# A change to a kernel

A Trainium2 kernel in raw Bass. Each change is traced through the code before it is run; then its result is given, and at the end why.

## The inputs

From the reference program:

~~~python
D_MODEL = 1024
BATCH = 1
SEQ = 512
DEPTH = 1
CHUNK = 64
N_META = 16
PAD_FRONT = (-N_META) % CHUNK
CONV_DIM = D_MODEL
CONV_WIDTH = 31
M_HEADS = 4
M_DV = D_MODEL // M_HEADS
M_DK = M_DV // 2
M_DIM = M_HEADS * M_DV
QK_SCALE = M_DK ** -0.5
N_EXPERTS = 32
TOP_K = 4
D_FF = D_MODEL
SWIGLU_ALPHA = 1.702
SWIGLU_LIMIT = 7.0
MOE_BLOCK = 128
NORM_EPS = 1e-5
NEG_GATE = -1.0e4
GLU_OFF = 0
Q_OFF = GLU_OFF + 2 * CONV_DIM
K_OFF = Q_OFF + M_HEADS * M_DK
V_OFF = K_OFF + M_HEADS * M_DK
I_OFF = V_OFF + M_DIM
F_OFF = I_OFF + M_HEADS
O_OFF = F_OFF + M_HEADS
GC_OFF = O_OFF + M_DIM
GM_OFF = GC_OFF + D_MODEL
N_IN = GM_OFF + D_MODEL
kernel_name = 'hybrid_conformer_mlstm_moe_block'
_drawn_inputs = setup_inputs
def setup_inputs(seed: int = 0) -> dict:
    key = jax.random.key(seed)
    ks = jax.random.split(key, 24)
    D = D_MODEL
    nrm = jax.random.normal
    b_in = 0.02 * nrm(ks[4], (DEPTH, N_IN), jnp.float32)
    b_in = b_in.at[:, F_OFF:O_OFF].add(jnp.linspace(3.0, 6.0, M_HEADS))
    return {
        'x': nrm(ks[0], (BATCH, SEQ, D), jnp.float32),
        'meta_tokens': nrm(ks[1], (N_META, D), jnp.float32),
        'norm_mix_g': 1.0 + 0.02 * nrm(ks[2], (DEPTH, D), jnp.float32),
        'w_in': nrm(ks[3], (DEPTH, D, N_IN), jnp.float32) * D ** -0.5,
        'b_in': b_in,
        'conv_dw_w': nrm(ks[5], (DEPTH, CONV_WIDTH, CONV_DIM), jnp.float32) * CONV_WIDTH ** -0.5,
        'conv_dw_b': 0.02 * nrm(ks[6], (DEPTH, CONV_DIM), jnp.float32),
        'conv_ln_g': 1.0 + 0.02 * nrm(ks[7], (DEPTH, CONV_DIM), jnp.float32),
        'conv_ln_b': 0.02 * nrm(ks[8], (DEPTH, CONV_DIM), jnp.float32),
        'conv_pw_w': nrm(ks[9], (DEPTH, CONV_DIM, D), jnp.float32) * CONV_DIM ** -0.5,
        'conv_pw_b': 0.02 * nrm(ks[10], (DEPTH, D), jnp.float32),
        'mlstm_norm_g': 1.0 + 0.02 * nrm(ks[11], (DEPTH, M_DIM), jnp.float32),
        'mlstm_out_w': nrm(ks[12], (DEPTH, M_DIM, D), jnp.float32) * M_DIM ** -0.5,
        'w_out': nrm(ks[13], (DEPTH, D, D), jnp.float32) * D ** -0.5,
        'norm_ffn_g': 1.0 + 0.02 * nrm(ks[14], (DEPTH, D), jnp.float32),
        'router_w': nrm(ks[15], (DEPTH, D, N_EXPERTS), jnp.float32) * D ** -0.5,
        'router_b': 0.01 * nrm(ks[16], (DEPTH, N_EXPERTS), jnp.float32),
        'expert_w1': nrm(ks[17], (DEPTH, N_EXPERTS, D, 2 * D_FF), jnp.float32) * D ** -0.5,
        'expert_b1': 0.02 * nrm(ks[18], (DEPTH, N_EXPERTS, 2 * D_FF), jnp.float32),
        'expert_w2': nrm(ks[19], (DEPTH, N_EXPERTS, D_FF, D), jnp.float32) * D_FF ** -0.5,
        'expert_b2': 0.02 * nrm(ks[20], (DEPTH, N_EXPERTS, D), jnp.float32),
        'final_norm_g': 1.0 + 0.02 * nrm(ks[21], (D,), jnp.float32),
    }
def setup_inputs(seed=0):
    import zlib
    import numpy as np
    out = dict(_drawn_inputs(seed))
    spreads = {}
    factors = {'expert_b1': 5.495, 'expert_b2': 6.268, 'final_norm_g': 2.746}
    for name, (base, spread) in spreads.items():
        noise = np.random.default_rng([zlib.crc32(name.encode()), seed]).standard_normal(out[name].shape)
        drawn = base * np.exp(spread * noise) if base else spread * noise
        out[name] = jnp.asarray(drawn.astype(out[name].dtype))
    for name, factor in factors.items():
        out[name] = (out[name] * factor).astype(out[name].dtype)
    return out
~~~

## The kernel

This version passes the check below. Parts that the changes do not touch are left out, as marked.

~~~python
import concourse.bass as bass
from concourse import mybir
from contextlib import ExitStack
import numpy as np
F32 = mybir.dt.float32
F32R = mybir.dt.float32r
BF16 = mybir.dt.bfloat16
I32 = mybir.dt.int32
U32 = mybir.dt.uint32
ACT = mybir.ActivationFunctionType
ALU = mybir.AluOpType
AX = mybir.AxisListType
P = 128
D = 1024
SEQ = 512
META = 16
NT = META + SEQ
HALF = NT // 2
KT = D // P
TT = SEQ // P
# ... lines 21 to 23 left out
VW = DV + 1
CHUNKS = TT + 1
CONV_W = 31
# ... lines 27 to 32 left out
NE = 32
TOPK = 4
DFF = D
# ... lines 36 to 56 left out
SLOTS = 96
TG = SLOTS // 32
CG = 4
# ... lines 60 to 62 left out
RING = 12
W1C = KT
LATE = 3
RC = DFF * 2
# ... lines 67 to 73 left out
def hybrid_block(nc, x, meta_tokens, norm_mix_g, w_in, b_in, conv_dw_w, conv_dw_b, conv_ln_g, conv_ln_b,
                 conv_pw_w, conv_pw_b, mlstm_norm_g, mlstm_out_w, w_out, norm_ffn_g, router_w, router_b,
                 expert_w1, expert_b1, expert_w2, expert_b2, final_norm_g, out):
    ctx = ExitStack()
    with ctx:
# ... lines 79 to 83 left out
        def at(name, shape, dt, offset):
            return nc.alloc_sbuf_tensor_at(name, shape, dt, offset=offset).ap()
# ... lines 86 to 106 left out
        ring_end = top[0]
# ... lines 108 to 116 left out
        taps, _ = take("taps", [P, KT, CONV_W])
        vec, _ = take("vec", [P, VEC_ROWS])
        small, _ = take("small", [P, 64])
        assert top[0] <= limit, (top[0], limit)
        h_buf = (h_tok, probs[:, :, 0:DV])
        x_sb = at("x_sb", [P, TT, D], F32, gates_at)
        g_bc = at("g_bc", [P, D], F32, gates_at + chan)
        meta_sb = at("meta_sb", [META, D], F32, gates_at + chan + size([P, D]))
        square_out = at("square_out", [P, D], F32, gates_at + chan + 2 * size([P, D]))
        vec_rows = at("vec_rows", [VEC_ROWS, P], F32, conv_at)
        tap_rows = at("tap_rows", [CONV_W, D], F32, conv_at + size([P, P]))
        wif = at("wif", [P, KT, P], F32, v_at)
        wif_hi = at("wif_hi", [P, KT, P], F32R, v_at + size([P, KT, P]))
        wif_lo = at("wif_lo", [P, KT, P], F32R, v_at + 2 * size([P, KT, P]))
        rows_at, row = v_at + 3 * size([P, KT, P]), size([HEADS, NT])
        i_row = at("i_row", [HEADS, NT], F32, rows_at)
        f_row = at("f_row", [HEADS, NT], F32, rows_at + row)
        t_row = at("t_row", [HEADS, NT], F32, rows_at + 2 * row)
        keep_row = at("keep_row", [HEADS, NT], F32, q_at)
        b_row = at("b_row", [HEADS, NT], F32, q_at + row)
        e_row = at("e_row", [HEADS, NT], F32, q_at + 2 * row)
        sg = at("sg", [P, 2, HALF], F32, probs_at)
        EVEN, ODD = 6, 7
        vb_bc = at("vb_bc", [P, D], F32, probs_at + size([P, D]))
        gate_rows = at("gate_rows", [P, NT], F32, state_at)
        m_row = at("m_row", [HEADS, NT], F32, state_at + row)
        inter_row = at("inter_row", [HEADS, NT], F32, state_at + 2 * row)
        squares = at("squares", [P, KT, SEQ], F32, gates_at + 2 * chan)
        channel_sum = at("channel_sum", [P, SEQ], F32, h_tok_at + size([P, SEQ]))
        square_total = at("square_total", [P, SEQ], F32, h_tok_at + size([P, SEQ]))
        silu_hi = at("silu_hi", [P, KT, SEQ], F32R, u_hi_at)
        silu_lo = at("silu_lo", [P, KT, SEQ], F32R, conv_at)
        h_hi = at("h_hi", [P, KT, SEQ], F32R, u_lo_at)
        h_lo = at("h_lo", [P, KT, SEQ], F32R, gates_at + chan)
        mix_hi = at("mix_hi", [P, KT, SEQ], F32R, u_hi_at)
        mix_lo = at("mix_lo", [P, KT, SEQ], F32R, gates_at)
# ... lines 153 to 159 stand in the diff
        def under_ring(name, shape, dt=F32):
            off = low[0]
            low[0] += size(shape, dt)
            assert low[0] <= ring_end - chunk * RING
            return at(name, shape, dt, off)
        gf_bc = under_ring("gf_bc", [P, D])
        w_router, _ = take("w_router", [P, KT, NE])
        logits, _ = take("logits", [P, TT, NE])
        assert top[0] <= limit, (top[0], limit)
        rb_bc = under_ring("rb_bc", [P, NE])
        best = under_ring("best", [P, TT, 8])
        best_idx = under_ring("best_idx", [P, TT, 8], U32)
        gate_w = under_ring("gate_w", [P, TT, TOPK])
        expert_f = under_ring("expert_f", [P, TT, TOPK])
        gate_sum = under_ring("gate_sum", [P, TT])
        n_passes = under_ring("n_passes", [P, 1], I32)
        count_max = under_ring("count_max", [P, 1])
        over = under_ring("over", [P, 8])
        carrier = under_ring("carrier", [1, 2 + TG])
        ffn_at = [stage_at]
        def in_stage(name, shape, dt=F32):
            off = ffn_at[0]
            ffn_at[0] += size(shape, dt)
            return at(name, shape, dt, off)
        u2 = in_stage("u2", [P, TT, D])
        assert ffn_at[0] <= stage_at + 2 * size([P, KT, GRP])
        last_g = at("last_g", [P, D], F32, ffn_at[0])
        one_hot = in_stage("one_hot", [P, TT, TOPK, NE])
        picked = in_stage("picked", [P, TT, TOPK, NE])
        mask = in_stage("mask", [P, TT, NE], BF16)
        place = in_stage("place", [P, TT, TOPK])
        passes_left = in_stage("passes_left", [P, TT * TOPK])
        gate_now = in_stage("gate_now", [P, TT, TOPK])
        gate_pick = in_stage("gate_pick", [P, TT, TOPK])
        gate_last = in_stage("gate_last", [P, TT])
# ... lines 195 to 203 left out
        row_of = in_stage("row_of", [P, TG, PASSES * NE + 1], I32)
        token_now = in_stage("token_now", [SLOTS, 1], I32)
        row_now = in_stage("row_now", [P, TG], I32)
# ... lines 207 to 211 left out
        hid = in_stage("hid", [P, TG, 2 * GRP])
        sig = in_stage("sig", [P, TG, GRP])
        act_v = in_stage("act_v", [P, TG, GRP])
        actT = in_stage("actT", [P, TG, KT, 32])
        y_out = in_stage("y_out", [P, TG, GRP])
# ... lines 217 to 223 left out
        assert ffn_at[0] <= gates_at + chan
        tile_size = TOPK * size([P, D])
        y_in = [at(f"y_in{i}", [P, TOPK, D], F32, stage_at if i == TT - 1 else ring_end - tile_size * (TT - 1 - i)) for i in range(TT)]
        y_last = at("y_last", [P, TT, D], F32, ring_end - tile_size * TT)
        empty_row, _ = take("empty_row", [P, GRP])
        assert top[0] <= limit, (top[0], limit)
        Y_ROWS = SEQ * TOPK * CG
        EMPTIED = (Y_ROWS + SEQ * CG) // (P * KT)
        u2_dram = nc.dram_tensor("u2_rows", [SEQ, D], F32).ap()
        y_dram = nc.dram_tensor("y_rows", [Y_ROWS + SEQ * CG, GRP], F32).ap()
# ... lines 234 to 246 left out
        h_rstd = small[:, 46:50]
# ... lines 248 to 278 left out
        gf_in, router_in, u2_made, u2_stored = sem("gf_in"), sem("router_in"), sem("u2_made"), [sem(f"u2_stored{i}") for i in range(TT)]
# ... lines 280 to 282 left out
        ring_in = [sem(f"ring_in{c}") for c in range(RING)]
        ring_used = [sem(f"ring_used{c}") for c in range(RING)]
# ... lines 285 to 296 left out
        def w_source(stage_pair, s, j):
# ... lines 298 to 304 left out
            return m.rearrange("(k p) n -> p k n", p=P)[:, :, bass.ds(j * step + (b0 if s else a0), GRP)]
# ... lines 306 to 310 left out
        IDX = 3 + TG
        ORDER = [TT] + list(range(TT))
# ... lines 313 to 316 left out
        def _(sp):
# ... lines 318 to 320 left out
                        sp.wait_ge(w_lo_made[s], n)
                    sp.dma_start(stage[:, s], source(s)).then_inc(w_in_sem[s], 16)
            def load_glu(n, first=False):
                for s in range(2):
                    if not first:
                        sp.wait_ge(w_lo_made[s], n)
                    for part, off in enumerate((0, GATE_OFF)):
                        cols = win[:, :, bass.ds(n * GRP + (off + P * s), P)]
                        sp.dma_start(stage[:, s, :, P * part:P * (part + 1)], cols).then_inc(w_in_sem[s], 16)
            win = w_in[0].rearrange("(k p) n -> p k n", p=P)
            xt = x[0].rearrange("(i p) d -> i p d", p=P)
            sp.dma_start(meta_sb, meta_tokens).then_inc(meta_in, 16)
            for i in range(TT):
                sp.dma_start(x_sb[:, i], xt[i]).then_inc(x_in[i], 16)
            load_glu(0, first=True)
            b2 = b_in[0]
            rows = [(B_A, b2[0:V_OFF], V_OFF // P), (B_SIG, b2[GC_OFF:GC_OFF + D], KT), (B_SIG + KT, b2[O_OFF:O_OFF + D], KT),
                    (B_SIG + 2 * KT, b2[GM_OFF:GM_OFF + D], KT), (LN_G, conv_ln_g[0], KT), (LN_B, conv_ln_b[0], KT),
                    (PW_B, conv_pw_b[0], KT), (MN_G, mlstm_norm_g[0], KT), (DW_B, conv_dw_b[0], KT)]
            for r, src, n in rows:
                sp.dma_start(vec_rows[r:r + n], src.rearrange("(r c) -> r c", c=P)).then_inc(vecs_in, 16)
            sp.dma_start(tap_rows, conv_dw_w[0]).then_inc(vecs_in, 16)
            with nc.allow_non_contiguous_dma(reason="8 biases"):
                for r, off in ((0, I_OFF), (F_ROW, F_OFF)):
                    sp.dma_start(if_bias[r:r + HEADS], b2[off:off + HEADS].rearrange("(r c) -> r c", c=1)).then_inc(vecs_in, 16)
            sp.dma_start(vb_bc, b_in[:, V_OFF:V_OFF + D].to_broadcast([P, D])).then_inc(vb_in, 16)
            with sp.Fori(1, 4) as j:
                load_glu(j)
            for stage_pair in (QK_PAIR, V_PAIR):
                for j in range(2):
                    load_pair(stage_pair + j, lambda s: w_source(stage_pair, s, j))
            for g, off in enumerate(SIG_OFFS):
                for j in range(2):
                    load_pair(SIG_PAIR + 2 * g + j, lambda s: win[:, :, off + (2 * j + s) * GRP:off + (2 * j + s + 1) * GRP])
            for stage_pair in (PW_PAIR, OW_PAIR):
                for j in range(2):
# ... lines 357 to 382 stand in the diff
                sp.wait_ge(u2_made, i + 1)
                sp.dma_start(u2_dram[P * i:P * (i + 1)], u2[:, i]).then_inc(u2_stored[i], 16)
            sp.wait_ge(moe_consts, 1)
            sp.dma_start(table.rearrange("(q i e) o -> i q (e o)", i=SLOTS, e=NE),
                         no_code.rearrange("i (q e) -> i q e", e=NE)).then_inc(table_set, 16)
            sp.wait_ge(mm_done, pair_tick(WO_PAIR + 1, 8))
            for m in range(PARTS):
                sp.dma_start(bias_rest[NE * m:NE * (m + 1), 0:2 * D], expert_b1[0]).then_inc(bias_in, 16)
                sp.dma_start(bias_rest[NE * m:NE * (m + 1), 2 * D:3 * D], expert_b2[0]).then_inc(bias_in, 16)
            sp.wait_ge(table_written, 16 * TT * TOPK)
            by_slot = table.rearrange("(q i e) o -> i q (e o)", i=SLOTS, e=NE)
            sp.dma_start(token_of[:, 0:PASSES * NE].rearrange("i (q e) -> i q e", e=NE), by_slot).then_inc(table_in, 16)
            for g in range(CG):
                for t in range(TG):
                    sp.dma_start(row_of[32 * g:32 * (g + 1), t, 0:PASSES * NE].rearrange("i (q e) -> i q e", e=NE),
# ... lines 398 to 405 stand in the diff
                    load_chunk(e, c)
            results = y_dram[0:Y_ROWS].rearrange("(i p r) n -> i p (r n)", i=TT, p=P)
            def load_results(q):
                n = q * NE + (NE - 1)
# ... lines 410 to 417 stand in the diff
            load_results(0)
            sp.wait_ge(passes_made, 1)
            passes = sp.value_load(n_passes[0:1, 0:1], min_val=1, max_val=PASSES)
            with sp.If(passes > 1):
                with sp.Fori(1, passes) as q:
                    with sp.Fori(0, NE) as e:
                        sp.wait_ge(summed, q * TT)
                        load_block(q * NE + e, e)
                    load_results(q)
            sp.wait_ge(y_stored, passes * (16 * TG * NE))
            last_rows = y_dram[Y_ROWS:Y_ROWS + SEQ * CG].rearrange("(i p r) n -> i p (r n)", i=TT, p=P)
            for i in range(TT):
                sp.dma_start(y_last[:, i], last_rows[i]).then_inc(y_loaded[TT], 16)
            for i in range(TT):
                sp.wait_ge(out_made, i + 1)
                sp.dma_start(out[0, P * i:P * (i + 1), :], h_res[:, i]).then_inc(stored, 16)
            sp.wait_ge(stored, 16 * TT)
        @block.gpsimd
        def _(pool):
            steps = [0]
            def chain(ins):
                steps[0] += 1
                ins.then_inc(pool_step, 1)
                pool.wait_ge(pool_step, steps[0])
            pool.sem_inc(head_out, 1)
            pool.sem_inc(y_made, 1)
            nc.gpsimd.memset(minus_half, -0.5).then_inc(mm_done, PAIR_TICKS)
            nc.gpsimd.memset(wif, 0.0).then_inc(ifw_zeroed, 1)
            nc.gpsimd.memset(ident, 0.0)
            chain(nc.gpsimd.memset(maskpos, 0.0))
            nc.gpsimd.affine_select(out=ident, in_=ident, compare_op=ALU.not_equal, fill=1.0, base=0,
                                    pattern=[[-1, P]], channel_multiplier=1).then_inc(consts_made, 1)
            nc.gpsimd.affine_select(out=maskpos, in_=maskpos, compare_op=ALU.is_ge, fill=MASKED, base=0,
                                    pattern=[[1, P]], channel_multiplier=-1).then_inc(consts_made, 1)
            nc.gpsimd.memset(mean_w, 1.0 / D).then_inc(consts_made, 1)
# ... lines 453 to 461 left out
            def rstd(rows, sums, to, n, done=None):
                chain(nc.gpsimd.tensor_scalar(to, sums, 1.0 / n, EPS, ALU.mult, ALU.add))
# ... lines 464 to 488 left out
            for t in range(KT):
                pool.wait_ge(sig_out, OG + t + 1)
                og = gates[:, OG + t]
                nc.gpsimd.tensor_scalar(og, og, vec[:, MN_G + t:MN_G + t + 1], None, ALU.mult).then_inc(og_made, 1)
            split_pair(PW_PAIR)
            for i in range(TT):
                pool.wait_ge(h_squared, HEADS * (i + 1))
                rstd(P, head_square, head_rstd, DV)
                nc.gpsimd.tensor_tensor(head_scale, head_rstd, den_inv, ALU.mult).then_inc(h_scaled, 1)
            with pool.Fori(PW_PAIR + 1, WO_PAIR + 2) as n:
                split_pair(n)
            def ffn_norm(i):
                pool.wait_ge(squared, CHUNKS + i + 1)
                rstd(P, h_square[:, i:i + 1], h_rstd[:, i:i + 1], D, rstd_made)
# ... lines 503 to 509 left out
            for g in range(CG):
# ... lines 511 to 528 left out
            for m in range(TT * TOPK):
                pool.wait_ge(dest_made, m // TOPK + 1)
                pool.indirect_dma_start(out=table, out_offset=bass.IndirectOffsetOnAxis(ap=dest[:, m:m + 1], axis=0),
# ... lines 532 to 535 left out
            def gather(n, copied):
                nc.gpsimd.tensor_copy(token_now, token_of[:, bass.ds(n, 1)]).then_inc(idx_step, 1)
                pool.wait_ge(idx_step, copied)
                carry_wait(0)
                pool.indirect_dma_start(out=xs, out_offset=None, in_=u2_dram,
                                        in_offset=bass.IndirectOffsetOnAxis(ap=token_now, axis=0),
# ... lines 542 to 545 left out
            last_row = pool.to_reg(Y_ROWS + SEQ * CG - 1)
# ... lines 547 to 550 left out
            with pool.Fori(0, passes) as q:
                with pool.Fori(0, NE) as e:
                    n = q * NE + e
                    nc.gpsimd.tensor_copy(row_now, row_of[:, :, bass.ds(n, 1)].rearrange("p t o -> p (t o)")).then_inc(idx_step, 1)
                    pool.wait_ge(xs_used, n + 2)
                    gather(n + 2, n * IDX + 4)
                    for t in range(TG):
                        pool.wait_ge(y_made, n * TG + (t + 2))
                        carry_wait(1 + t)
                        pool.indirect_dma_start(out=y_dram, out_offset=bass.IndirectOffsetOnAxis(ap=row_now[:, t:t + 1], axis=0),
                                                in_=y_out[:, t], in_offset=None, bounds_check=last_row,
                                                oob_is_err=False).then_inc(y_stored, 16)
                    pool.wait_ge(y_stored, (n + 1) * (16 * TG))
# ... lines 564 to 575 left out
        def _(act):
# ... lines 577 to 586 left out
            for m, i in enumerate(ORDER):
                n = P if i < TT else META
                act.wait_ge(x_in[i] if i < TT else meta_in, 16)
                src = x_sb[:, i] if i < TT else meta_sb
                if m:
                    act.wait_ge(squared, m)
                nc.scalar.activation(square_out[0:n], src, ACT.Square, accum_out=square_sum[0:n, i:i + 1]).then_inc(squared, 1)
            for j, (i, h) in enumerate(PARTS_OF_U):
# ... lines 595 to 597 left out
                dst, src = (u_hi[:, 4 * h:4 * h + 4, META + P * i:META + P * (i + 1)], banks[:, j % 8].rearrange("p (k t) -> p k t", t=P)) \
                    if i < TT else (u_hi[:, :, 0:META], banks[:, j % 8, 0:KT * META].rearrange("p (k t) -> p k t", t=META))
                nc.scalar.activation(dst, src, ACT.Copy).then_inc(u_hi_made, 1)
# ... lines 601 to 672 left out
            def sigmoid_pair(j):
                n = SIG_PAIR + j
                for s in range(2):
                    for c in range(GT):
                        act.wait_ge(mm_done, pair_tick(n, (5 + 3 * c) if s else 1 + c))
                        t = 2 * s + c
                        nc.scalar.activation(gates[:, bass.ds(4 * j + t, 1), :], banks[:, 4 + c:5 + c], ACT.Sigmoid,
                                             bias=vec[:, bass.ds(4 * j + (B_SIG + t), 1)]).then_inc(sig_out, 1)
# ... lines 681 to 683 left out
            def head_exp(h):
                act.wait_ge(e_made, TT * (h + 1))
                nc.scalar.activation(probs[:, bass.ds(h, 1)], probs[:, bass.ds(h, 1)], ACT.Exp, scale=-1.0).then_inc(d_made, 1)
# ... lines 687 to 752 left out
            for i in range(TT):
                act.wait_ge(wo_out, TT + i + 1)
                nc.scalar.activation(u2[:, i], h_res[:, i], ACT.Square, accum_out=h_square[:, i:i + 1]).then_inc(squared, 1)
# ... lines 756 to 772 left out
            def pick_rows(e):
                nc.scalar.activation(row_pick, expert_row[:, bass.ds(e, 1)].to_broadcast([PARTS * NE, 32]), ACT.Copy).then_inc(bias_made, 1)
# ... lines 775 to 778 left out
            with act.Fori(0, passes) as q:
                with act.Fori(0, NE) as e:
# ... lines 781 to 786 left out
                    def sigmoid(t):
                        act.wait_ge(glu_made, n * TG + (t + 1))
                        nc.scalar.activation(sig[:, t], hid[:, t, 0:GRP], ACT.Sigmoid, scale=ALPHA).then_inc(sig_made, 1)
                    for t in range(TG):
# ... lines 791 to 795 left out
            for i in range(TT):
                act.wait_ge(summed, passes * TT + (i + 1))
                nc.scalar.activation(y_in[i][:, 0], h_res[:, i], ACT.Square, accum_out=f_square[:, i:i + 1]).then_inc(squared, 1)
        @block.tensor
        def _(pe):
# ... lines 801 to 808 left out
            def channel_tile(s, c, src, dst, span, ticks=None):
                hi, lo = src
# ... lines 811 to 881 left out
            def token_tile(s, src, dst, span, ticks=None):
                hi, lo = src
# ... lines 884 to 1044 left out
            pe.wait_ge(router_in, 32)
            pe.wait_ge(wo_out, TT)
            def row_transposes(i):
                pe.wait_ge(u2_made, i + 1)
                for f in range(2):
                    if i >= 2:
                        pe.wait_ge(u2T_made, 2 * (i - 2) + f + 1)
                    for k in range(4):
                        col = P * (4 * f + k)
                        last = nc.tensor.transpose(banks[:, 4 * (1 - i % 2) + f, P * k:P * (k + 1)], u2[:, i, col:col + P], ident)
# ... lines 1055 to 1068 left out
            def first_rows(m, i):
                pe.wait_ge(in_slot_made, i + 1)
                for k in range(4):
                    col = P * (4 * m + k)
                    last = nc.tensor.matmul(banks[:, X_BANKS[m], SLOTS * k:SLOTS * (k + 1)], u2[:, i, col:col + P], in_slot[:, i],
                                            start=False, stop=i == TT - 1 and k == 3)
                if i == TT - 1:
                    last.then_inc(rows_mm if m == 0 else xs_used, 1)
            row_transposes(0)
            for i in range(TT):
                if i + 1 < TT:
                    row_transposes(i + 1)
                pe.wait_ge(u2T_made, 2 * (i + 1))
                if i >= 2:
                    pe.wait_ge(mask_made, i - 1)
                for k in range(KT):
                    last = nc.tensor.matmul(banks[:, 6 + i % 2, 0:NE], u2T[:, i % 2, k], w_router[:, k], start=k == 0, stop=k == KT - 1)
                last.then_inc(logits_mm, 1)
                if i:
                    places(i - 1)
                if i == 1:
                    no_rows(0)
                elif i:
                    first_rows(0, i - 2)
            places(TT - 1)
            no_rows(1)
            first_rows(1, 0)
            first_rows(1, 1)
            first_rows(0, TT - 2)
            first_rows(0, TT - 1)
            places(TT)
            for i in range(TT - 2, TT):
                first_rows(1, i)
            def x_transposes(n):
                pe.wait_ge(xs_in, n * 16)
                for k in range(KT):
                    last = nc.tensor.transpose(banks[:, k // 4, SLOTS * (k % 4):SLOTS * (k % 4 + 1)], xs[:, P * k:P * (k + 1)],
                                               ident[0:SLOTS, 0:SLOTS])
                last.then_inc(xs_used, 1)
            pe.wait_ge(passes_made, 1)
            passes = pe.value_load(n_passes[0:1, 0:1], min_val=1, max_val=PASSES)
            with pe.Fori(0, passes) as q:
                with pe.Fori(0, NE) as e:
# ... lines 1112 to 1132 stand in the diff
                                    banks[32 * g:32 * (g + 1), 3].rearrange("p (c j) -> p c j", j=64), row_pick,
                                    bias_parts[:, 0:2 * D].rearrange("p (c g j) -> p g c j", g=CG, j=64)[:, g],
                                    start=True, stop=True, tile_position=(0, 32 * g))
                            last.then_inc(bias_mm, 1)
                            for g in range(CG):
                                last = nc.tensor.matmul(banks[32 * g:32 * (g + 1), 4, 0:GRP], row_pick,
# ... lines 1139 to 1151 stand in the diff
                        pe.wait_ge(actT_made, n * TG + (t + 1))
                        for k in range(KT):
                            if t == 0 and k % 2 == 0:
                                pe.wait_ge(ring_in[W1C + k // 2], (n + 1) * 16)
                            for g in range(CG):
                                last = nc.tensor.matmul(banks[32 * g:32 * (g + 1), 3 + t, 0:GRP], actT[:, t, k],
                                                        w2_ring[k // 2][:, k % 2, GRP * g:GRP * (g + 1)],
                                                        start=k == 0, stop=k == KT - 1, tile_position=(0, 32 * g))
                            if t == TG - 1 and k % 2 == 1 and k < KT - 1:
                                last.then_inc(ring_used[W1C + k // 2], 1)
                        last.then_inc(y_mm, 1)
                    second(0)
                    pe.wait_ge(actT_made, n * TG + 2)
                    x_transposes(n + 1)
                    second(1)
                    second(2)
        def scale_out(dve, i):
            if i == 0:
                dve.wait_ge(last_g_in, 16)
            dve.wait_ge(rstd_made, CHUNKS + TT + i + 1)
            nc.vector.scalar_tensor_tensor(out=h_res[:, i], in0=h_res[:, i], scalar=f_rstd[:, i:i + 1], in1=last_g,
                                           op0=ALU.mult, op1=ALU.mult).then_inc(out_made, 1)
        @block.vector
        def _(dve):
            steps = [0]
            def chain(ins):
                steps[0] += 1
                ins.then_inc(dve_step, 1)
                dve.wait_ge(dve_step, steps[0])
            dve.wait_ge(g_in, 16)
            def scaled_rows(n, i):
                dve.wait_ge(rstd_made, n + 1)
                rows, m = (x_sb[:, i], P) if i < TT else (meta_sb, META)
                nc.vector.scalar_tensor_tensor(out=rows, in0=rows, scalar=row_rstd[0:m, i:i + 1], in1=g_bc[0:m],
                                               op0=ALU.mult, op1=ALU.mult).then_inc(scaled, 1)
            def low_part(j):
                dve.wait_ge(u_hi_made, j + 1)
                i, h = PARTS_OF_U[j]
                if i < TT:
                    span = (slice(None), slice(4 * h, 4 * h + 4), slice(META + P * i, META + P * (i + 1)))
                    src = banks[:, j % 8].rearrange("p (k t) -> p k t", t=P)
                else:
                    span = (slice(None), slice(None), slice(0, META))
                    src = banks[:, j % 8, 0:KT * META].rearrange("p (k t) -> p k t", t=META)
                nc.vector.tensor_tensor(u_lo[span], src, u_hi[span].bitcast(F32), ALU.subtract).then_inc(u_lo_made, 1)
# ... lines 1197 to 1204 left out
            def forget_sizes():
                dve.wait_ge(if_rows, 4)
                nc.vector.scalar_tensor_tensor(out=t_row, in0=f_row, scalar=-1.0, in1=f_row, op0=ALU.mult, op1=ALU.max).then_inc(abs_f, 1)
            def gate_scans():
                dve.wait_ge(softplus, 1)
                chain(nc.vector.scalar_tensor_tensor(out=f_row, in0=f_row, scalar=0.0, in1=t_row, op0=ALU.min, op1=ALU.subtract))
                chain(nc.vector.tensor_tensor_scan(b_row, keep_row, f_row, 0.0, ALU.mult, ALU.add))
# ... lines 1212 to 1219 left out
                chain(nc.vector.tensor_scalar(minus_m_end, m_row[:, META - 1::P], -1.0, None, ALU.mult))
                nc.vector.tensor_tensor(b_row, b_row, m_row, ALU.add).then_inc(m_rows, 1)
            conv_at_step = [0]
            def conv_on(count):
                for step in range(conv_at_step[0], conv_at_step[0] + count):
                    ct, w = divmod(step, CONV_STEPS)
                    even, odd, src = banks[:, EVEN], banks[:, ODD], conv_in[:, ct, min(w, CONV_W - 1):min(w, CONV_W - 1) + SEQ]
# ... lines 1227 to 1230 left out
                    if w == 0:
                        dve.wait_ge(glu_out, 2 * ct + 2)
                        nc.vector.tensor_scalar(even, src, taps[:, ct, 0:1], vec[:, DW_B + ct:DW_B + ct + 1],
                                                ALU.mult, ALU.add).then_inc(conv_step, 1)
                    elif w == 1:
                        nc.vector.tensor_scalar(odd, src, taps[:, ct, 1:2], None, ALU.mult).then_inc(conv_step, 1)
                    elif w < CONV_W:
                        acc = odd if w % 2 else even
                        to = conv[:, ct] if w == CONV_W - 2 else acc
                        nc.vector.scalar_tensor_tensor(out=to, in0=src, scalar=taps[:, ct, w:w + 1], in1=acc,
                                                       op0=ALU.mult, op1=ALU.add).then_inc(conv_step, 1)
# ... lines 1242 to 1246 left out
            for unit in range(2 * KT):
                ct, h = unit // 2, unit % 2
                dve.wait_ge(glu_sig, unit + 1)
                nc.vector.scalar_tensor_tensor(out=conv_in[:, ct, PADL + HALF * h:PADL + HALF * (h + 1)],
                                               in0=banks[:, 2 * slot_of(unit), 0:HALF], scalar=vec[:, ct:ct + 1], in1=sg[:, h],
                                               op0=ALU.add, op1=ALU.mult).then_inc(glu_out, 1)
# ... lines 1253 to 1275 left out
            def head_probs(h):
                one = bass.ds(h, 1)
# ... lines 1278 to 1283 left out
                nc.vector.tensor_tensor(q_sb[:, one], q_sb[:, one], banks[:, 2:3], ALU.mult)
                dve.wait_ge(d_made, h + 1)
                nc.vector.tensor_tensor(probs[:, one], probs[:, one], banks[:, 3:4], ALU.mult).then_inc(head_out, 1)
# ... lines 1287 to 1300 left out
            for k in range(KT):
                nc.vector.tensor_tensor(conv[:, k], conv[:, k], banks[:, 0], ALU.mult).then_inc(normed, 1)
            def update_state(c):
                for h in range(HEADS):
                    dve.wait_ge(outer_mm, HEADS * c + h + 1)
                    src = banks[:, 2 + h % 2, 0:VW]
                    if c == 0:
                        nc.vector.tensor_copy(state[:, h], src).then_inc(state_out, 1)
                    else:
                        dve.wait_ge(h_mm, HEADS * (c - 1) + h + 1)
                        nc.vector.scalar_tensor_tensor(out=state[:, h], in0=state[:, h], scalar=decay[:, h, c - 1:c], in1=src,
                                                       op0=ALU.mult, op1=ALU.add).then_inc(state_out, 1)
            def gated(i):
                dve.wait_ge(og_made, KT)
                for f in range(2):
                    dve.wait_ge(ht_mm, 2 * i + f + 1)
                    og = gates[:, OG + 4 * f:OG + 4 * f + 4, P * i:P * (i + 1)]
                    nc.vector.tensor_tensor(og, og, banks[:, f].rearrange("p (d t) -> p d t", t=P), ALU.mult).then_inc(ht_gated, 1)
# ... lines 1319 to 1330 left out
            for i in range(TT):
# ... lines 1332 to 1335 left out
                chain(nc.vector.scalar_tensor_tensor(out=den_inv, in0=den, scalar=-1.0, in1=cols[:, i + 1, FLOOR_ROW:FLOOR_ROW + HEADS],
                                                     op0=ALU.mult, op1=ALU.max))
# ... lines 1338 to 1340 left out
                if i >= 2:
                    dve.wait_ge(ht_mm, 2 * (i - 1))
                nc.vector.tensor_copy(h_buf[i % 2], banks[:, 4:8, 0:DV]).then_inc(h_taken, 1)
                if i + 1 < TT:
                    update_state(i + 1)
                if i:
                    gated(i - 1)
                if i >= 2:
                    split_rest(i - 2)
                if i:
                    silu_rests(i)
            split_rest(TT - 2)
            gated(TT - 1)
            split_rest(TT - 1)
            for j in range(2):
                for t in range(4):
                    dve.wait_ge(mm_done, pair_tick(PW_PAIR + j, (1 + t) if t < 2 else 3 * t - 1))
                    g = gates[:, GC + 4 * j + t]
                    nc.vector.scalar_tensor_tensor(out=g, in0=banks[:, PW_BANKS[t]], scalar=vec[:, PW_B + 4 * j + t:PW_B + 4 * j + t + 1],
                                                   in1=g, op0=ALU.add, op1=ALU.mult).then_inc(pw_out, 1)
            for j in range(2):
                for t in range(4):
                    n = 4 * j + t
                    dve.wait_ge(mm_done, pair_tick(OW_PAIR + j, (1 + t) if t < 2 else 3 * t - 1))
                    g, m = gates[:, GC + n], gates[:, GM + n]
                    nc.vector.tensor_tensor(m, m, banks[:, OW_BANKS[j][t]], ALU.mult).then_inc(ow_out, 1)
                    dve.wait_ge(ow_out, n + 1)
                    nc.vector.tensor_tensor(g, g, m, ALU.add).then_inc(mixed, 1)
                    dve.wait_ge(mix_hi_made, n + 1)
                    nc.vector.tensor_tensor(mix_lo[:, n], g, mix_hi[:, n].bitcast(F32), ALU.subtract).then_inc(mix_lo_made, 1)
            dve.wait_ge(res_in, 16)
            for j in range(2):
                for i in range(TT):
                    dve.wait_ge(mm_done, pair_tick(WO_PAIR + j, 3 + i if i < TT - 1 else 8))
                    r = h_res[:, i, 512 * j:512 * (j + 1)]
                    nc.vector.tensor_tensor(r, r, banks[:, 4 * (1 - j) + i], ALU.add).then_inc(wo_out, 1)
# ... lines 1377 to 1384 stand in the diff
                dve.wait_ge(logits_mm, i + 1)
                chain(nc.vector.tensor_tensor(logits[:, i], banks[:, 6 + i % 2, 0:NE], rb_bc, ALU.add))
                chain(nc.vector.max(best[:, i], logits[:, i]))
                chain(nc.vector.max_index(best_idx[:, i], best[:, i], logits[:, i]))
                chain(nc.vector.tensor_copy(expert_f[:, i], best_idx[:, i, 0:TOPK]))
                chain(nc.vector.tensor_tensor(one_hot[:, i], expert_id.unsqueeze(1).to_broadcast([P, TOPK, NE]),
                                              expert_f[:, i].unsqueeze(2).to_broadcast([P, TOPK, NE]), ALU.is_equal))
                with nc.allow_low_precision(reason="ones and zeros"):
                    nc.vector.tensor_reduce(mask[:, i], one_hot[:, i].rearrange("p k e -> p e k"), axis=AX.X, op=ALU.add).then_inc(mask_made, 1)
            def find_slots(i):
                dve.wait_ge(place_mm, i + 1)
                nc.vector.scalar_tensor_tensor(out=in_slot[:, i], in0=slot_no, scalar=banks[:, 2, 0:1],
                                               in1=mask[:, i, 0:1].to_broadcast([P, SLOTS]), op0=ALU.is_equal,
                                               op1=ALU.mult).then_inc(in_slot_made, 1)
                chain(nc.vector.tensor_tensor(picked[:, i], one_hot[:, i], banks[:, 2, 0:NE].unsqueeze(1).to_broadcast([P, TOPK, NE]),
                                              ALU.mult))
                chain(nc.vector.tensor_reduce(place[:, i], picked[:, i], axis=AX.X, op=ALU.add))
                nc.vector.scalar_tensor_tensor(out=dest[:, TOPK * i:TOPK * (i + 1)], in0=place[:, i], scalar=float(NE), in1=expert_f[:, i],
                                               op0=ALU.mult, op1=ALU.add).then_inc(dest_made, 1)
            for i in range(TT):
                choose(i)
                if i:
                    find_slots(i - 1)
            find_slots(TT - 1)
            nc.vector.tensor_tensor(gate_w, best[:, :, 0:TOPK], best[:, :, 0:1].to_broadcast([P, TT, TOPK]), ALU.subtract).then_inc(shifted, 1)
            dve.wait_ge(bias_split, 1)
            nc.vector.tensor_tensor(bias_rest, bias_rest, bias_parts, ALU.subtract).then_inc(bias_split, 1)
            dve.wait_ge(place_mm, TT + 1)
            chain(nc.vector.reduce_max(count_max, banks[:, 2, 0:NE], axis=AX.X))
            chain(nc.vector.tensor_scalar(over[:, 0:PASSES - 1], steps96, count_max, None, ALU.is_lt))
            chain(nc.vector.tensor_reduce(count_max, over[:, 0:PASSES - 1], axis=AX.X, op=ALU.add))
            nc.vector.tensor_scalar(n_passes, count_max, 1.0, None, ALU.add).then_inc(passes_made, 1)
            dve.wait_ge(gate_exp, 1)
            chain(nc.vector.tensor_reduce(gate_sum, gate_w, axis=AX.X, op=ALU.add))
            chain(nc.vector.reciprocal(gate_sum, gate_sum))
            chain(nc.vector.tensor_tensor(gate_w, gate_w, gate_sum.unsqueeze(2).to_broadcast([P, TT, TOPK]), ALU.mult))
# ... lines 1421 to 1424 left out
            dve.wait_ge(rows_in, 16 * CG * TG)
            for t in range(TG):
                rows = row_of[:, t, 0:PASSES * NE].rearrange("p (q e) -> p q e", e=NE)[:, :, NE - 1]
                chain(nc.vector.tensor_scalar(rows, rows, 2, None, ALU.arith_shift_right))
                chain(nc.vector.tensor_scalar(rows, rows, float(Y_ROWS // CG), None, ALU.add))
            nc.vector.tensor_scalar(row_of, row_of, float(CG), group_of, ALU.mult, ALU.add).then_inc(tables_made, 1)
            nc.vector.tensor_copy(passes_left, count_max.to_broadcast([P, TT * TOPK]))
            chain(nc.vector.scalar_tensor_tensor(out=gate_pick, in0=expert_f, scalar=float(NE - 1), in1=gate_w, op0=ALU.is_equal, op1=ALU.mult))
            chain(nc.vector.tensor_reduce(gate_last, gate_pick, axis=AX.X, op=ALU.add))
            passes = dve.value_load(n_passes[0:1, 0:1], min_val=1, max_val=PASSES)
            STEPS = 4 * TG
            SUMS = 2 + TT * (TOPK - 1)
            with dve.Fori(0, passes) as q:
                def expert(n, between=None):
# ... lines 1439 to 1443 left out
                    def clamped(t):
                        dve.wait_ge(hid_mm, n * TG + (t + 1))
# ... lines 1446 to 1448 left out
                    def activated(t):
                        lin = hid[:, t, GRP:2 * GRP]
                        dve.wait_ge(glu_made, n * TG + (t + 1))
                        own(nc.vector.scalar_tensor_tensor(out=lin, in0=lin, scalar=1.0, in1=hid[:, t, 0:GRP], op0=ALU.add, op1=ALU.mult))
                        dve.wait_ge(sig_made, n * TG + (t + 1))
                        own(nc.vector.tensor_tensor(act_v[:, t].rearrange("p (c q j) -> p c j q", q=2, j=32),
                                                    lin.rearrange("p (c j q) -> p c j q", q=2, j=32),
                                                    sig[:, t].rearrange("p (c j q) -> p c j q", q=2, j=32), ALU.mult))
                        nc.vector.transpose(actT[:, t].rearrange("p k s -> p (k s)"), act_v[:, t]).then_inc(actT_made, 1)
                    dve.wait_ge(bias_made, n * 3 + 2)
                    for t in range(TG):
                        clamped(t)
                        activated(t)
                    assert k[0] == STEPS
                    dve.wait_ge(bias_made, n * 3 + 3)
                    dve.wait_ge(idx_step, n * IDX + 3)
                    for t in range(TG):
                        dve.wait_ge(y_mm, n * TG + (t + 1))
# ... lines 1467 to 1471 left out
                nc.vector.scalar_tensor_tensor(out=gate_now.rearrange("p i k -> p (i k)"), in0=passes_left, scalar=0.0,
                                               in1=gate_w.rearrange("p i k -> p (i k)"), op0=ALU.is_equal, op1=ALU.mult).then_inc(sum_step, 1)
# ... lines 1474 to 1476 left out
                def combine(m):
# ... lines 1478 to 1482 left out
                    nc.vector.scalar_tensor_tensor(out=h_res[:, i], in0=y_in[i][:, j], scalar=gate_now[:, i, j:j + 1], in1=h_res[:, i],
                                                   op0=ALU.mult, op1=ALU.add).then_inc(summed if j == TOPK - 1 else sum_step, 1)
                def between(t):
                    if t < TG - 1:
# ... lines 1487 to 1489 left out
                for m in range(3 * (TG - 1), TT * TOPK):
# ... lines 1491 to 1493 left out
            for i in range(TT):
                nc.vector.scalar_tensor_tensor(out=h_res[:, i], in0=y_last[:, i], scalar=gate_last[:, i:i + 1], in1=h_res[:, i],
                                               op0=ALU.mult, op1=ALU.add).then_inc(summed, 1)
# ... lines 1497 to 1499 left out
_INS = ['x', 'meta_tokens', 'norm_mix_g', 'w_in', 'b_in', 'conv_dw_w', 'conv_dw_b', 'conv_ln_g', 'conv_ln_b',
        'conv_pw_w', 'conv_pw_b', 'mlstm_norm_g', 'mlstm_out_w', 'w_out', 'norm_ffn_g', 'router_w', 'router_b',
        'expert_w1', 'expert_b1', 'expert_w2', 'expert_b2', 'final_norm_g']
# ... lines 1503 to 1520 left out
~~~

## The check

Each version is built for the chip and then run in the instruction-level simulator with its race detector on. The run must end, and the outputs must be finite and agree with the reference within bounds. A version can fail by a data race, a semaphore race, a deadlock, NaN or inf, wrong values, a read of memory that it has not written, or a refusal by the build. The simulator fills memory that was never written with NaN and refuses most reads of bytes that still belong to an earlier tile.

## Change 1, to the kernel above

~~~diff
--- before.py
+++ after.py
@@ -153,7 +153,7 @@
         h_res = at("h_res", [P, TT, D], F32, probs_at)
         GC, OG, GM = 0, KT, 2 * KT
         chunk = size([P, RC])
-        w1_ring = [at(f"w1_ring{c}", [P, 2, DFF], F32, ring_end - chunk * (c + 1)) for c in range(W1C)]
+        w1_pair = [at(f"w1_pair{j}", [P, 2, 2, DFF], F32, ring_end - 2 * chunk * (j + 1)) for j in range(W1C // 2)]
         w2_ring = [at(f"w2_ring{c}", [P, 2, D], F32, ring_end - chunk * (W1C + c + 1)) for c in range(RING - W1C)]
         assert ring_end - chunk * RING >= gates_at + chan
         low = [gates_at + chan]
@@ -357,26 +357,27 @@
                     load_pair(stage_pair + j, lambda s: w_source(stage_pair, s, j))
             def load_chunk(e, c):
                 if c < W1C:
-                    src = expert_w1[0, bass.ds(e, 1), P * c:P * (c + 1), :].rearrange("e p (g n) -> p (e g) n", g=2)
-                    sp.dma_start(w1_ring[c], src).then_inc(ring_in[c], 16)
+                    assert c % 2 == 0
+                    src = expert_w1[0, bass.ds(e, 1), P * c:P * (c + 2), :].rearrange("e (p r) n -> p (e r n)", p=P)
+                    sp.dma_start(w1_pair[c // 2].rearrange("p r h n -> p (r h n)"), src).then_inc(ring_in[c], 16)
                 else:
                     m = c - W1C
                     src = expert_w2[0, bass.ds(e, 1), 2 * P * m:2 * P * (m + 1), :].rearrange("e (p k) n -> p (e k) n", p=P)
                     sp.dma_start(w2_ring[m], src).then_inc(ring_in[c], 16)
             sp.wait_ge(h_lo_made, 2 * TT)
             sp.dma_start(h_res, x[0].rearrange("(i p) d -> p i d", p=P)).then_inc(res_in, 16)
-            for c in range(4):
+            for c in range(0, 4, 2):
                 load_chunk(0, c)
             load_pair(WO_PAIR, lambda s: w_source(WO_PAIR, s, 0))
             sp.wait_ge(mm_done, pair_tick(PW_PAIR + 1, 8))
-            for c in range(4, 6):
-                load_chunk(0, c)
+            load_chunk(0, 4)
             load_pair(WO_PAIR + 1, lambda s: w_source(WO_PAIR, s, 1))
             sp.wait_ge(mm_done, pair_tick(OW_PAIR + 1, 8))
             sp.wait_ge(mixed, KT)
-            for c in range(6, RING):
+            for c in [6] + list(range(W1C, RING)):
                 load_chunk(0, c)
-            sp.dma_start(w_router, router_w[0].rearrange("(k p) e -> p k e", p=P)).then_inc(router_in, 16)
+            sp.dma_start(w_router.rearrange("p (m r) e -> p m (r e)", r=2),
+                         router_w[0].rearrange("(m p r) e -> p m (r e)", p=P, r=2)).then_inc(router_in, 16)
             sp.dma_start(rb_bc, router_b.to_broadcast([P, NE])).then_inc(router_in, 16)
             sp.dma_start(gf_bc, norm_ffn_g.to_broadcast([P, D])).then_inc(gf_in, 16)
             for i in range(TT):
@@ -398,8 +399,8 @@
                                  by_slot[32 * t:32 * (t + 1)]).then_inc(rows_in, 16)
             sp.dma_start(last_g, final_norm_g.rearrange("(a d) -> a d", a=1).to_broadcast([P, D])).then_inc(last_g_in, 16)
             def load_block(n, e):
-                for c in range(RING):
-                    if c in (W1C - 1, RING - 1):
+                for c in list(range(0, W1C, 2)) + list(range(W1C, RING)):
+                    if c in (W1C - 2, RING - 1):
                         sp.wait_ge(hid_mm if c < W1C else y_mm, n * TG)
                     else:
                         sp.wait_ge(ring_used[c], n)
@@ -410,8 +411,7 @@
                 sp.wait_ge(y_stored, n * (16 * TG))
                 for i in reversed(range(TT)):
                     if i < TT - 1:
-                        for c in range(2 * (TT - 2 - i), 2 * (TT - 2 - i) + 2):
-                            sp.wait_ge(ring_used[c], n + 1)
+                        sp.wait_ge(ring_used[2 * (TT - 2 - i)], n + 1)
                     sp.dma_start(y_in[i], results[i].rearrange("p (k d) -> p k d", k=TOPK)).then_inc(y_loaded[i], 16)
             with sp.Fori(1, NE) as e:
                 load_block(e, e)
@@ -1112,21 +1112,23 @@
                     n = q * NE + e
                     def hidden(k, t):
                         for g in range(CG):
-                            units = w1_ring[k].rearrange("p h (c g j) -> p g (h c) j", g=CG, j=64)[:, g]
+                            units = w1_pair[k // 2][:, k % 2].rearrange("p h (c g j) -> p g (h c) j", g=CG, j=64)[:, g]
                             last = nc.tensor.matmul(banks[32 * g:32 * (g + 1), t].rearrange("p (c j) -> p c j", j=64),
                                                     xT[:, k, 32 * t:32 * (t + 1)], units,
                                                     start=k == 0, stop=k == KT - 1, tile_position=(0, 32 * g))
                         return last
                     pe.wait_ge(xT_made, (n + 1) * 2)
                     for k in range(KT - LATE):
-                        pe.wait_ge(ring_in[k], (n + 1) * 16)
+                        if k % 2 == 0:
+                            pe.wait_ge(ring_in[k], (n + 1) * 16)
                         if k == KT - LATE - 1:
                             pe.wait_ge(bias_split, PARTS + 3)
                             pe.wait_ge(y_made, n * TG + 1)
                             pe.wait_ge(bias_made, n * 3 + 1)
                         for t in range(TG):
                             last = hidden(k, t)
-                        last.then_inc(ring_used[k], 1)
+                        if k % 2:
+                            last.then_inc(ring_used[k - 1], 1)
                         if k == KT - LATE - 1:
                             for g in range(CG):
                                 last = nc.tensor.matmul(
@@ -1139,13 +1141,12 @@
                                                         bias_parts[:, 2 * D + GRP * g:2 * D + GRP * (g + 1)],
                                                         start=True, stop=True, tile_position=(0, 32 * g))
                             last.then_inc(bias_mm, 1)
-                    for k in range(KT - LATE, KT):
-                        pe.wait_ge(ring_in[k], (n + 1) * 16)
+                    pe.wait_ge(ring_in[KT - 2], (n + 1) * 16)
                     for t in range(TG):
                         for k in range(KT - LATE, KT):
                             last = hidden(k, t)
-                            if t == TG - 1 and k < KT - 1:
-                                last.then_inc(ring_used[k], 1)
+                            if t == TG - 1 and k % 2 and k < KT - 1:
+                                last.then_inc(ring_used[k - 1], 1)
                         last.then_inc(hid_mm, 1)
                     def second(t):
                         pe.wait_ge(bias_made, n * 3 + 3)
@@ -1377,8 +1378,11 @@
             dve.wait_ge(gf_in, 16)
             for i in range(TT):
                 dve.wait_ge(rstd_made, CHUNKS + i + 1)
-                nc.vector.scalar_tensor_tensor(out=u2[:, i], in0=h_res[:, i], scalar=h_rstd[:, i:i + 1], in1=gf_bc,
-                                               op0=ALU.mult, op1=ALU.mult).then_inc(u2_made, 1)
+                for r in range(2):
+                    last = nc.vector.scalar_tensor_tensor(out=u2[:, i].rearrange("p (m r c) -> p m r c", r=2, c=P)[:, :, r],
+                                                          in0=h_res[:, i, r::2].rearrange("p (m c) -> p m c", c=P), scalar=h_rstd[:, i:i + 1],
+                                                          in1=gf_bc[:, r::2].rearrange("p (m c) -> p m c", c=P), op0=ALU.mult, op1=ALU.mult)
+                last.then_inc(u2_made, 1)
             dve.wait_ge(router_in, 32)
             dve.wait_ge(moe_consts, 2)
             def choose(i):
~~~

### Trace

1. The hunks, in order.
 - Buffers: `w1_ring` (8 tiles `[P, 2, DFF]`) becomes `w1_pair` (4 tiles `[P, 2, 2, DFF]`) at `ring_end - 2 * chunk * (j + 1)`.
 - `load_chunk` for c below 8 moves 256 rows of `expert_w1` in one DMA onto `ring_in[c]`, c even. The prologue calls load c = 0, 2, then 4, then 6 and 8..11. `w_router` is loaded with a new row order.
 - `load_block` walks 0, 2, 4, 6, 8..11, and c = 6 now waits on `hid_mm`.
 - `load_results` waits on one `ring_used` per tile of `y_in`.
 - PE: `hidden` reads `w1_pair[k // 2][:, k % 2]`. The waits on `ring_in` and increments of `ring_used` use even indices only.
 - DVE: `u2[:, i]` is made by two instructions with strided inputs and one `u2_made` increment.

2. Addresses. `size([P, RC])` is 2048 * 4 = 8192 bytes. Pair j starts at ring_end - 16384*(j+1) and is 2*2*1024*4 = 16384 bytes long, so pair 0 ends at ring_end and pair 3 starts at ring_end - 65536. `w2_ring[0]` starts at ring_end - 8192*9 and ends at ring_end - 65536. There is no overlap, and the total is unchanged. Pair j covers exactly the old chunks 2j and 2j+1.

3. W1 layout. The source `"e (p r) n -> p (e r n)"` over rows 256j..256j+255 puts row 256j + 2p + r at partition p, offset 2048r. The largest slice is c = 6: rows 768..1023, in bounds. In a partition, r steps 2048 and n steps 1, so (r n) is one run of 4096 elements. The size-1 e folds in as it does in the `(e k)` form of the w2 load. The destination, flattened, is also 4096 elements. Offset 2048r + 1024h + n is `[r, h, n]`, so h remains the half of the 2048 columns. Partition is dim 0 on the SBUF side, as the Trainium skill's SBUF page requires. The count is one run or a few per partition, far below the descriptor limit.

4. Does the stationary operand carry the same row order? `hidden(k, t)` contracts partition p of `xT[:, k]` with W1 row 256*(k//2) + 2p + k%2. `u2` is written through `"p (m r c) -> p m r c"`, so position 256m + 128r + c receives `h_res[:, i, r::2]` element 128m + c, which is column 2*(128m + c) + r = 256m + 2c + r. Transposing `xs[:, P * k:P * (k + 1)]` with k = 2m + r puts column 256m + 2c + r on partition c. Trial: k = 5, p = 3 gives row 512 + 6 + 1 = 519; position 640 + 3 holds column 512 + 6 + 1 = 519. They agree. The first block takes `first_rows`, which reads the same `u2` columns, and gathered blocks read `u2_dram`, stored from `u2[:, i]`. Both are permuted alike.

5. Is `gf_bc` permuted with it? `gf_bc[:, r::2]` with the same rearrange pairs g with its own column. Yes.

6. Router. `"(m p r) e -> p m (r e)"` puts router row 256m + 2p + r on partition p, slot (m, r); the destination `"p (m r) e -> p m (r e)"` makes k = 2m + r. `u2T[:, i % 2, k]` holds column 256m + 2p + r. The match holds. The r, e pair is 64 contiguous elements on both sides. `router_in` still reaches 32 with two DMAs.

7. Are other users of the hidden order affected? `h_res` is only read by the DVE change. The combination, the final norm and `last_g` act on `h_res` in natural order. The biases and w2 are indexed by output columns or by d_ff, which stay as before.

8. DVE pair of instructions. Only the second one increments `u2_made`; can PE or the SP store read the r = 0 half too early? The Trainium skill describes VectorE's queue as strict FIFO, so the completion of the second implies that of the first. The printed code also leans on this: `q_sb` is written without an increment, ahead of `then_inc(head_out, 1)`. The two write disjoint halves and read nothing that the other writes, so no wait is owed between them. Its warning about read-after-write on one engine does not apply. `last.then_inc(u2_made, 1)` closes it, and the counts 1..4 are kept.

9. ACT's square writes `u2[:, i]` as scratch before. GpSimd waits `squared, CHUNKS + i + 1`, then raises `rstd_made`, and DVE waits `rstd_made, CHUNKS + i + 1`. Both halves come after that wait. The shapes are [P, 4, 128] for out and both inputs, all SBUF, with a `[P, 1]` scalar. Stepped fp32 reads start at 4-byte multiples. Legal.

10. PE waits. KT - LATE = 5. The first loop waits `ring_in[0]` at k = 0, `[2]` at k = 2, `[4]` at k = 4. The second part waits `ring_in[KT - 2]` = `ring_in[6]` and reads k = 5 (pair 2, already waited for) and k = 6, 7 (pair 3). Every pair is awaited before its first read. Each has one DMA of 16 per block, so (n + 1)*16 is exact, and the previous DMA on it finished before its reader could release the slot.

11. PE releases. k = 1 raises `ring_used[0]`, k = 3 raises `ring_used[2]`, k = 4 raises nothing. In the second part, at t = 2, k = 5 raises `ring_used[4]`. Could a read of pair 2 remain? Reads with k = 4 ended in the first loop, and k = 5 at t = 0, 1 was issued earlier; MATMULs complete in program order by the Trainium skill's TensorE page, so nothing remains. Pair 3 has k = 6 and 7; k = 7 at t = 2 is released by the third `hid_mm`, and `sp.wait_ge(hid_mm ..., n * TG)` at c = 6 takes it. At n = 1 that is 3; at n = 31 it is 93, after block 30.

12. `load_block` indices: 0, 2, 4 wait `ring_used[c] >= n`, each raised once per block. 8, 9, 10 are raised in `second` at k = 1, 3, 5; 11 uses `y_mm`. No odd index below 8 is waited on in the printed lines.

13. Could the later release of pair 2 close a cycle? SP for block n stops at c = 4 until block n-1 reaches t = 2, k = 5. PE there needs `ring_in[6]` for block n-1, which SP issued wholly before block n. For block 0, c = 6 is in the prologue, after `mixed`, with no need of experts. It also needs `hid`/`y` progress of block n-1, whose w2 chunks were issued before too. No cycle.

14. Prologue memory. c = 0, 2 write the old chunks 0..3 at the same point; c = 4 writes the old 4, 5 after `PW_PAIR + 1`; c = 6 writes the old 6, 7 after `mixed`. No byte is overwritten earlier than before.

15. Results. A tile of `y_in` is 16384 bytes. i = 2 lies on pair 0 and waits `ring_used[0]`; i = 1 on pair 1 waits `[2]`; i = 0 on pair 2 waits `[4]`, each for n + 1 = 32 at q = 0. `y_last` lies on pair 3 and follows the wait on all of `y_stored`, which follows every w1 read. Refills for q >= 1 still wait `summed, q * TT`.

16. Numerics. The contraction is only regrouped among K tiles, so fp32 rounding of logits changes in the last bits. A top-4 flip needs a near tie among 512 tokens, which is improbable.

17. Weighing: layouts, counts and releases all agree. The riskiest new access is the refill of pair 2 against PE's reads, closed by `if t == TG - 1 and k % 2 and k < KT - 1` raising `ring_used[4]` after the last read. Some PE and SP lines are left out, and a leftover use of an odd index there could not be seen. The forecast is a pass.

Verdict before the run: it passes the check (chance of passing: 91 in 100).

### Result

The version passed the check.

## Why change 1 passed

A near version deadlocked:

~~~text
DeadlockException: Deadlock detected!
simulate(): machine quiescent with 9 timeline(s) still parked — deadlock:
  The program has branches, so an instruction said to be still to come may never run.
  Core 0: SP is stuck at I-396 (DMACopy, kernel.py:416): ring_used1 (Sem216) is 0 and must be >= 32. Nothing found on this core adds to it.
  Core 0: PL is stuck at I-854 (TensorTensor, kernel.py:545): y_made (Sem238) is 96 and must be >= 97. DVE I-6609 (TensorTensor, kernel.py:1472) adds 1 on each pass of its loop, and DVE is stuck in that loop at I-6733; 5 more instructions would add to it.
[cut]
~~~

From that version to this one:

~~~diff
--- before.py
+++ after.py
@@ -412,6 +412,5 @@
                 for i in reversed(range(TT)):
                     if i < TT - 1:
-                        for c in range(2 * (TT - 2 - i), 2 * (TT - 2 - i) + 2):
-                            sp.wait_ge(ring_used[c], n + 1)
+                        sp.wait_ge(ring_used[2 * (TT - 2 - i)], n + 1)
                     sp.dma_start(y_in[i], results[i].rearrange("p (k d) -> p k d", k=TOPK)).then_inc(y_loaded[i], 16)
             with sp.Fori(1, NE) as e:
~~~

The change cuts the w1 semaphores in use: `ring_in` from eight to four, `ring_used` from seven to three. Of the w1 `ring_used`, PE now raises only 0, 2 and 4: `last.then_inc(ring_used[k - 1], 1)` under `if k % 2:` (k = 1, 3) and under `k % 2 and k < KT - 1` (k = 5). So `ring_used[0]`, `[2]` and `[4]` gain 1 per block, and 1, 3, 5 and 6 gain nothing. Every waiter must follow.

The easiest one to miss is `load_results`. Its line `sp.wait_ge(ring_used[2 * (TT - 2 - i)], n + 1)` names 0, 2, 4 for i = 2, 1, 0. A `y_in` tile is 4 * 4096 = 16384 bytes, exactly one `w1_pair`, so one wait covers all the bytes that the tile overwrites. The release comes with the last matmul that reads the pair, and the Trainium skill's TensorE page says that matmuls complete in program order.

The near version kept the loop over two indices. At q = 0, n + 1 = 32. For i = 2 it waited on 0, then on 1: the message says `ring_used1 (Sem216) is 0 and must be >= 32`, with nothing found that adds to it. SP stopped there, and Pool's wait for `y_made` 97 is likely a consequence, through DVE waiting for results never loaded.

The deciding rule, that a wait needs increments able to reach it, comes from the code and the message.

The trace in hindsight. The forecast was right. Step 15 decided it, with steps 11 and 12: it placed each `y_in` tile on its pair, matched 0, 2 and 4 to the increments on PE, and recounted to n + 1 = 32 at q = 0. Steps 3 to 6 closed the other risk, the common row order of w1, `u2`, `gf_bc` and the router.

Step 16 rested on a guess that no top-4 choice flips; the pass shows only that the outputs stayed within the bounds for the tested inputs. The remark in step 17 about a leftover odd index in left-out lines is also settled for the simulated run. What the same code does on a chip was not run.

To carry over. When a change merges ring slots and stops raising some of their semaphores, list every wait on the old indices, including those of later code that reuses the ring's bytes, and check that each named semaphore is still raised often enough and covers the bytes overwritten.
